# A change to a kernel

A Trainium2 kernel in Tile for eight cores. Each change is traced through the code before it is run; then its result is given, and at the end why.

## The inputs

From the reference program:

~~~python
D_MODEL = 1024
BATCH = 1
SEQ = 1024
DEPTH = 1
GRID_W = 64
D_MIX = D_MODEL
GDN_WIDTH = D_MIX // 2
NA_WIDTH = D_MIX - GDN_WIDTH
GDN_HEAD_DIM = 128
GDN_HEADS = GDN_WIDTH // GDN_HEAD_DIM
NA_HEAD_DIM = 64
NA_HEADS = NA_WIDTH // NA_HEAD_DIM
CONV_WIDTH = 5
GDN_CHUNK = 64
GDN_CONV_CH = 3 * GDN_WIDTH
NA_WIN_R = 8
NA_WIN_C = 16
NA_QBLK_C = 16
NA_KSPAN_C = NA_QBLK_C + NA_WIN_C
D_FF = 4 * D_MODEL
DEEPNORM_ALPHA = (2 * DEPTH) ** 0.25
DEEPNORM_BETA = (8 * DEPTH) ** -0.25
LN_EPS = 1e-5
RMS_EPS = 1e-6
SPLIT_POINTS = (3 * GDN_WIDTH, 4 * GDN_WIDTH, 4 * GDN_WIDTH + 2 * GDN_HEADS, 4 * GDN_WIDTH + 4 * GDN_HEADS)
D_IN = 4 * GDN_WIDTH + 4 * GDN_HEADS + 3 * NA_WIDTH
kernel_name = "hybrid_gdn_natten_deepnorm_encoder"
_first_inputs = setup_float32
_narrow_inputs = setup_float32
~~~

The reference program's inputs, by name, type and shape, before any split over the cores:

~~~text
x: bfloat16 [1, 1024, 1024]
ln_in_g: bfloat16 [1024]
ln_in_b: bfloat16 [1024]
w_in: bfloat16 [1, 1024, 3600]
conv_w: bfloat16 [1, 5, 1536]
a_log: bfloat16 [1, 2, 4]
dt_bias: bfloat16 [1, 2, 4]
gdn_norm_g: bfloat16 [1, 128]
rpb: bfloat16 [1, 8, 15, 31]
na_norm_g: bfloat16 [1, 64]
w_out: bfloat16 [1, 1024, 1024]
ln1_g: bfloat16 [1, 1024]
ln1_b: bfloat16 [1, 1024]
w1: bfloat16 [1, 1024, 4096]
b1: bfloat16 [1, 4096]
w2: bfloat16 [1, 4096, 1024]
b2: bfloat16 [1, 1024]
ln2_g: bfloat16 [1, 1024]
ln2_b: bfloat16 [1, 1024]
~~~

## The kernel

This version passes the check below.

~~~python
import math
from contextlib import ExitStack
import ml_dtypes
import numpy as np
import concourse.bass as bass
from concourse import mybir
from concourse import replica_groups as rgp
F32 = mybir.dt.float32
BF = mybir.dt.bfloat16
ACT = mybir.ActivationFunctionType
ALU = mybir.AluOpType
AX = mybir.AxisListType
PSUM = bass.MemoryType.PSUM
T = 1024
D = 1024
NT = 8
ALPHA = 2 ** 0.25
LN_EPS = 1e-5
RMS_EPS = 1e-6
NEGBIG = -1e30
PAD = 160
RL1 = 2 * PAD + 465
SPANS = (0, 8, 24, 32)
def input_shard_spec():
    return {}
def _na_valid(own_reversed):
    t = np.arange(T)
    act = T - 1 - t if own_reversed else t
    r, c = act // 64, act % 64
    r0 = np.clip(r - 4, 0, 8)
    c0 = np.clip(c - 8, 0, 48)
    rv = (r[None, :] >= r0[:, None]) & (r[None, :] < r0[:, None] + 8)
    cv = (c[None, :] >= c0[:, None]) & (c[None, :] < c0[:, None] + 16)
    return rv & cv
def _na_masks():
    out = np.zeros((2, 128, 3, 384), np.float32)
    for d in range(2):
        v = _na_valid(bool(d))
        for ti, j in enumerate((0, 1, 3)):
            q = np.arange(8)[:, None] * 64 + 16 * j + np.arange(16)[None, :]
            k = np.arange(12)[:, None] * 64 + SPANS[j] + np.arange(32)[None, :]
            m = v[q.reshape(-1)][:, k.reshape(-1)]
            assert (m.sum(1) == 128).all()
            out[d, :, ti, :] = np.where(m, 0.0, NEGBIG)[::-1]
    return out.reshape(2, 128, 3 * 384)
NROW = 50
def _consts():
    i = np.arange(128)
    eye = np.eye(128)
    perm = np.stack([eye, eye[::-1]])
    lv = np.zeros((128, 7, 128))
    for n in range(7):
        b = 1 << n
        s, c = i[:, None], i[None, :]
        lv[:, n, :] = -1.0 * ((s // (2 * b) == c // (2 * b)) & ((s // b) % 2 == 0) & ((c // b) % 2 == 1))
    neg = np.where(i[None, :] < i[:, None], -30000.0, 0.0)
    nw = np.zeros((128, 256))
    nw[:64, :128] = 1.0 / 64
    nw[64:, :128] = RMS_EPS / 64
    nw[64:, 128:] = 1.0 / 64
    nw[:64, 128:] = RMS_EPS / 64
    tri = (i[:, None] <= i[None, :]).astype(np.float32)
    sl = (i[:, None] > i[None, :]).astype(np.float32)
    cb = np.concatenate([eye, np.ones((128, 128)), tri, sl, neg, eye[::-1], nw, np.full((128, 128), 1.0 / 128),
                         lv.reshape(128, 896)], axis=1)
    cf = np.concatenate([tri, sl, np.ones((128, 128)), eye[::-1]], axis=1)
    rp = np.zeros((2, 15, 15))
    for d in range(2):
        for r in range(15):
            rp[d, r, (r // 5) * 5 + 4 - r % 5 if d == 1 else r] = 1.0
    bf = ml_dtypes.bfloat16
    return cb.astype(bf), cf.astype(np.float32), perm.astype(bf), rp.astype(bf)
def kernel(tc, ins, outs):
    with ExitStack() as st:
        _body(tc, ins, outs, st)
def _body(tc, ins, outs, st):
    nc = tc.nc
    pe, act, dve, pool, sp = nc.tensor, nc.scalar, nc.vector, nc.gpsimd, nc.sync
    GROUPS = [list(range(8))]
    cb, cf, perm, rp = _consts()
    h_cb = nc.inline_tensor(cb, name="k_cb")
    h_cf = nc.inline_tensor(cf, name="k_cf")
    h_perm = nc.inline_tensor(perm, name="k_perm")
    h_rp = nc.inline_tensor(rp, name="k_rp")
    h_mask = nc.inline_tensor(_na_masks().astype(ml_dtypes.bfloat16), name="k_mask")
    NCB = cb.shape[1]
    ET = mybir.EngineType
    pre0 = act.preload_act_table_set("natural_log_exp_and_others")
    pid = nc.partition_id()
    dr = pid // 4
    hd = pid % 4
    def pl(name, side, bufs=1, stack=None, **kw):
        return (stack or st).enter_context(tc.tile_pool(name=name, bufs=bufs, side=side, **kw))
    ps = st.enter_context(tc.tile_pool(name="ps", bufs=1, space=PSUM))
    P1 = pl("persist", "left")
    WB = pl("wbuf", "left", bufs=3)
    projst, mixst, lnst = ExitStack(), ExitStack(), ExitStack()
    EA = pl("early", "left", stack=projst)
    MB = pl("mixb", "right", stack=mixst)
    LN = pl("lnin", "right", stack=lnst)
    TAGS = {"A": 2, "G": 4, "N": 1, "O": 1}
    def bank(name, dt=F32, tag="A"):
        return ps.tile([128, 512 if dt == F32 else 1024], dt, name=name, tag=tag, bufs=TAGS[tag])
    def v3(ap, c=128):
        return ap.rearrange("p (a c) -> p a c", c=c)
    def v2(ap):
        return ap.rearrange("p a c -> p (a c)")
    def bc(ap, n=128):
        return ap.unsqueeze(2).to_broadcast([128, ap.shape[1], n])
    x = ins["x"][0]
    w_in = ins["w_in"][0]
    cbt = P1.tile([128, NCB], BF, name="cbt")
    eye, ones_b, tri_b, sl_b, neg, flip = [cbt[:, 128 * i:128 * i + 128] for i in range(6)]
    nwt = cbt[:, 768:1024]
    mean_b = cbt[:, 1024:1152]
    lvm = cbt[:, 1152:2048]
    cft = P1.tile([128, 512], F32, name="cft")
    tri, sl, ones_f, flip_f = [cft[:, 128 * i:128 * i + 128] for i in range(4)]
    pm = P1.tile([128, 128], BF, name="pm")
    rowsA = P1.tile([16, 128], BF, name="rowsA")
    rowsC = P1.tile([15, 128], BF, name="rowsC")
    rows = P1.tile([NROW, 128], BF, name="rows")
    perm_rows = P1.tile([15, 15], BF, name="perm_rows")
    al2 = P1.tile([128, 16], BF, name="al2")
    WQ, WK, WV, WNQ, WNK, WNV, WAB = [128 * i for i in range(7)]
    wraw = EA.tile([128, 8, 784], BF, name="wraw")
    spq = [None]
    in_manual = [False]
    def after(ins, other):
        tc.add_manual_dep(ins.ins, other.ins.name, mybir.DependencyInfo(mybir.DependencyClass.Sync, mybir.DependencyReason.DATA), reason="order of loads")
    def spd(out, in_):
        if spq[0] is None or in_manual[0]:
            spq[0] = sp.dma_start(out=out, in_=in_)
        else:
            with tc.issue_after(spq[0].ins):
                spq[0] = sp.dma_start(out=out, in_=in_)
        return spq[0]
    def wcol(dst, off, width=128):
        spd(wraw[:, :, dst:dst + width], w_in[:, bass.ds(off, width)].rearrange("(k p) f -> p k f", p=128))
    wz = EA.tile([128, 8, 512], BF, name="wz")
    xt = [LN.tile([128, D], BF, name=f"xt{i}") for i in range(6)]
    rps = LN.tile([1, 4 * RL1], BF, name="rps")
    bias = MB.tile([128, 6, 384], BF, name="bias")
    bmask = EA.tile([128, 3, 384], BF, name="bmask")
    strip = nc.dram_tensor("rp_strip", [2 * RL1], BF)
    dj = nc.dram_tensor("rp_cols", [2, 3, 16, 19, 32], BF)
    Zt = [[MB.tile([128, 4, 128], BF, name=f"Z{n}_{h}") for h in range(2)] for n in range(1, 7)]
    wlt = [[MB.tile([128, 4, 128], BF, name=f"wl{n}_{h}") for h in range(2)] for n in range(1, 7)]
    eye4 = eye.unsqueeze(1).to_broadcast([128, 4, 128])
    def const(name, v):
        t = P1.tile([128, 1], F32, name=name)
        dve.memset(t[:], v)
        return t
    def x_load(i):
        spd(xt[i][:], x[bass.ds(dr * ((7 - 2 * i) * 128) + i * 128, 128), :])
    def early_loads():
        act.dma_start(out=cbt[:, 0:1152], in_=h_cb[:, 0:1152])
        act.dma_start(out=rowsA[0:8, :], in_=ins["ln_in_g"].rearrange("(k p) -> k p", p=128))
        act.dma_start(out=rowsA[8:16, :], in_=ins["ln_in_b"].rearrange("(k p) -> k p", p=128))
        act.dma_start(out=al2[:, 0:8], in_=ins["a_log"].rearrange("a b c -> (a b c)").partition_broadcast(128))
        act.dma_start(out=al2[:, 8:16], in_=ins["dt_bias"].rearrange("a b c -> (a b c)").partition_broadcast(128))
        x_load(0)
        spd(pm[:], h_perm[bass.ds(dr, 1)].rearrange("a p f -> (a p) f"))
        x_load(1)
        x_load(2)
        x_load(3)
        x_load(4)
        spd(wraw[:, :, WAB:WAB + 16], w_in[:, 2048:2064].rearrange("(k p) f -> p k f", p=128))
        x_load(5)
        wcol(WK, hd * 128 + 512)
        wcol(WV, hd * 128 + 1024)
        wcol(WQ, hd * 128)
        spd(cft[:], h_cf[:, :])
        spd(cbt[:, 1152:NCB], h_cb[:, 1152:NCB])
        spd(v2(bmask[:]), h_mask[bass.ds(dr, 1)].rearrange("a p f -> (a p) f"))
        wcol(WNK, hd * 128 + 2576)
        wcol(WNQ, hd * 128 + 2064)
        wcol(WNV, hd * 128 + 3088)
        spd(wz[:], w_in[:, 1536:2048].rearrange("(k p) f -> p k f", p=128))
    def vec_dmas():
        for s in (1, 2, 0):
            pool.dma_start(out=rowsC[5 * s:5 * s + 5, :], in_=ins["conv_w"][0, :, bass.ds(hd * 128 + s * 512, 128)])
        pool.dma_start(out=perm_rows[:], in_=h_rp[bass.ds(dr, 1)].rearrange("a p f -> (a p) f"))
        src = ins["rpb"].rearrange("l h r c -> l h (r c)")[0, bass.ds(hd * 2, 2), :]
        pool.dma_start(out=v3(rps[:], RL1)[:, 0:2, PAD:PAD + 465], in_=src.unsqueeze(0))
        pool.dma_start(out=rows[0:1, :], in_=ins["gdn_norm_g"][:, :])
    def vec_dmas2():
        pool.dma_start(out=rows[1:33, :], in_=ins["b1"][0].rearrange("(k p) -> k p", p=128))
        pool.dma_start(out=rows[33:34, 0:64], in_=ins["na_norm_g"][:, :])
        pool.dma_start(out=rows[33:34, 64:128], in_=ins["na_norm_g"][:, :])
        pool.dma_start(out=rows[34:42, :], in_=ins["ln1_g"][0].rearrange("(k p) -> k p", p=128))
        pool.dma_start(out=rows[42:50, :], in_=ins["ln1_b"][0].rearrange("(k p) -> k p", p=128))
    def flip_rpb():
        r4 = v3(rps[:], RL1)
        pool.tensor_copy(out=r4[:, 2:4, PAD:PAD + 465], in_=r4[:, 0:2, PAD:PAD + 465][:, :, ::-1])
        spd(strip[:].unsqueeze(0), rps[0:1, bass.ds(dr * 2 * RL1, 2 * RL1)])
    def dj_dmas():
        a0 = strip[:]
        for h in range(2):
            for ti, sh in enumerate((0, 8, 16)):
                spd(dj[h, ti], bass.AP(a0.tensor, h * RL1 + PAD - sh, [[1, 16], [31, 19], [1, 32]]))
    bias_last = []
    def bias_dmas():
        dj0 = dj[:]
        for h in range(2):
            for ti in range(3):
                bias_last.append(spd(bias[:, h * 3 + ti, :], bass.AP(dj0.tensor, (h * 3 + ti) * 16 * 608, [[32, 8], [608, 16], [1, 384]])))
    def part(ap, n, odd):
        return ap.rearrange("p i (m two b) -> p i m two b", two=2, b=1 << n)[:, :, :, odd, :]
    def zinit():
        for n in range(1, 7):
            for h in range(2):
                pool.tensor_copy(out=part(Zt[n - 1][h][:], n, 1), in_=part(eye4, n, 1))
    def wlinit():
        for n in range(1, 7):
            for h in range(2):
                pool.memset(part(wlt[n - 1][h][:], n, 0), 0.0)
    cols = P1.tile([128, 65], F32, name="cols")
    colsb = P1.tile([128, 15], BF, name="colsb")
    cols1a = P1.tile([128, 16], F32, name="cols1a")
    dg = EA.tile([128, 15, 128], BF, name="dg")
    def taps():
        pcols = bank("pcols", tag="N")
        pe.matmul(pcols[:, 0:15], lhsT=rowsC[:], rhs=perm_rows[:], start=True, stop=True)
        dve.tensor_copy(out=colsb[:], in_=pcols[:, 0:15])
        for s in (1, 2, 0):
            pool.tensor_tensor(out=dg[:, 5 * s:5 * s + 5, :], in0=eye.unsqueeze(1).to_broadcast([128, 5, 128]),
                               in1=colsb[:, 5 * s:5 * s + 5].unsqueeze(2).to_broadcast([128, 5, 128]), op=ALU.mult)
    def other_cols():
        pcols = bank("pcols2", tag="N")
        pe.matmul(pcols[:, 0:NROW], lhsT=rows[:], rhs=eye[0:NROW, 0:NROW], start=True, stop=True)
        dve.tensor_copy(out=cols[:, 15:65], in_=pcols[:, 0:NROW])
        dve.tensor_scalar(out=cols1a[:], in0=cols[:, 49:65], scalar1=ALPHA, scalar2=None, op0=ALU.mult)
    colsA = P1.tile([128, 16], F32, name="colsA")
    xT = EA.tile([128, 8, 768], BF, name="xT")
    mvs, rss, pts = {}, {}, {}
    def ln_stats(i):
        mv = LN.tile([128, 2], F32, name=f"mv{i}")
        bs = LN.tile([128, 2, 6], F32, name=f"bs{i}")
        rs = LN.tile([128, 1], F32, name=f"rs{i}")
        dve.bn_stats(out=bs[:, 0, :], in_=xt[i][:, 0:512])
        dve.bn_stats(out=bs[:, 1, :], in_=xt[i][:, 512:1024])
        dve.bn_aggr(out=mv[:], in_=bs[:])
        if i == 5:
            rv = LN.tile([128, 1], F32, name="rv5")
            dve.tensor_scalar(out=rv[:], in0=mv[:, 1:2], scalar1=LN_EPS, scalar2=None, op0=ALU.add)
            pool.tensor_tensor(out=rs[:], in0=rv[:], in1=mhalf[:], op=ALU.pow)
            mvs[i], rss[i] = mv, rs
            return
        act.activation(out=rs[:], in_=mv[:, 1:2], func=ACT.Ln, bias=epsln[:])
        act.activation(out=rs[:], in_=rs[:], func=ACT.Exp, scale=-0.5)
        mvs[i], rss[i] = mv, rs
    def ln_stats_act(i):
        mv = LN.tile([128, 2], F32, name=f"mv{i}")
        rs = LN.tile([128, 1], F32, name=f"rs{i}")
        jk = LN.tile([128, D], BF, name="jk", tag="jk", bufs=1)
        act.activation(out=jk[:], in_=xt[i][:], func=ACT.Copy, scale=-1.0 / D, accum_out=mv[:, 0:1])
        act.activation(out=jk[:], in_=xt[i][:], func=ACT.Square, bias=mv[:, 0:1], accum_out=mv[:, 1:2])
        act.activation(out=rs[:], in_=mv[:, 1:2], func=ACT.Ln, scale=1.0 / D, bias=epsln[:])
        act.activation(out=rs[:], in_=rs[:], func=ACT.Exp, scale=-0.5)
        mvs[i], rss[i] = mv, rs
        negated.add(i)
    negated = set()
    def ln_apply_a(i):
        xn = LN.tile([128, D], BF, name="xn", tag="xn", bufs=4)
        dve.tensor_scalar(out=xn[:], in0=xt[i][:], scalar1=mvs[i][:, 0:1], scalar2=rss[i][:], op0=ALU.add if i in negated else ALU.subtract, op1=ALU.mult)
        xns[i] = xn
    xns = {}
    def ln_apply(i):
        ln_apply_a(i)
        ln_apply_t(i)
    def ln_apply_t(i):
        xn = xns[i]
        gp, a = i // 4, i % 4
        if a == 0:
            pts[gp] = [bank(f"pt{gp}{m}", BF, tag=tg) for m, tg in enumerate("GGGG" if gp == 0 else "AA")]
        w = 512 if gp == 0 else 256
        per = 2 if gp == 0 else 4
        for k in range(8):
            o = (k % per) * w + a * 128
            pe.transpose(pts[gp][k // per][:, o:o + 128], xn[:, k * 128:(k + 1) * 128], pm[:])
    def ln_evac(gp, k, on_act):
        w = 512 if gp == 0 else 256
        per = 2 if gp == 0 else 4
        src = pts[gp][k // per][:, (k % per) * w:(k % per) * w + w]
        o = xT[:, k, gp * 512:gp * 512 + w]
        if on_act:
            act.activation(out=o, in_=src, func=ACT.Identity, scale=colsA[:, k:k + 1], bias=colsA[:, 8 + k:9 + k])
        else:
            dve.tensor_scalar(out=o, in0=src, scalar1=colsA[:, k:k + 1], scalar2=colsA[:, 8 + k:9 + k], op0=ALU.mult, op1=ALU.add)
    def proj(off, lo, n, tag="A"):
        p = bank("pj", tag=tag)
        for m, k in enumerate((0, 2, 1, 4, 3, 5, 6, 7)):
            pe.matmul(p[:, 0:n], lhsT=wraw[:, k, off:off + 128], rhs=xT[:, k, lo:lo + n], start=(m == 0), stop=(m == 7))
        return p
    hx = [EA.tile([128, 516], BF, name=f"hx{s}") for s in range(3)]
    own = [MB.tile([128, 512], BF, name=f"own{s}") for s in range(3)]
    snd = [MB.tile([128, 512], BF, name=f"snd{s}") for s in range(3)]
    rcv = [MB.tile([128, 512], BF, name=f"rcv{s}") for s in range(3)]
    abx = P1.tile([128, 4, 16], F32, name="abx")
    ext = P1.tile([128, 4, 16], F32, name="ext")
    gbt = P1.tile([128, 4, 16], F32, name="gbt")
    nea = P1.tile([128, 8], F32, name="nea")
    gbo = P1.tile([128, 2, 4], F32, name="gbo")
    absel = P1.tile([128, 4, 2], F32, name="absel")
    absnd = P1.tile([128, 4, 2], F32, name="absnd")
    abrcv = P1.tile([128, 4, 2], F32, name="abrcv")
    SEC = (WQ, WK, WV)
    def ab_prep():
        act.activation(out=nea[:], in_=al2[:, 0:8], func=ACT.Exp)
    def ab_proj():
        p = bank("pab", tag="O")
        for i in range(4):
            for k in range(8):
                pe.matmul(p[:, i * 16:(i + 1) * 16], lhsT=xT[:, k, i * 128:(i + 1) * 128], rhs=wraw[:, k, WAB:WAB + 16], start=(k == 0), stop=(k == 7))
        pab = v3(p[:, 0:64], 16)
        dve.tensor_tensor(out=abx[:, :, 0:8], in0=pab[:, :, 0:8], in1=al2[:, 8:16].unsqueeze(1).to_broadcast([128, 4, 8]), op=ALU.add)
        dve.tensor_scalar(out=ext[:, :, 8:16], in0=pab[:, :, 8:16], scalar1=-1.0, scalar2=80.0, op0=ALU.mult, op1=ALU.min)
        dve.scalar_tensor_tensor(out=ext[:, :, 0:8], in0=abx[:, :, 0:8], scalar=-1.0, in1=abx[:, :, 0:8], op0=ALU.mult, op1=ALU.min)
    def ab_act():
        act.activation(out=ext[:], in_=ext[:], func=ACT.Exp)
        act.activation(out=abx[:, :, 8:16], in_=ext[:, :, 0:8], func=ACT.Ln, bias=1.0)
    def ab_fin():
        dve.tensor_scalar(out=gbt[:, :, 8:16], in0=ext[:, :, 8:16], scalar1=1.0, scalar2=None, op0=ALU.add)
        dve.reciprocal(out=gbt[:, :, 8:16], in_=gbt[:, :, 8:16])
        dve.scalar_tensor_tensor(out=gbt[:, :, 0:8], in0=abx[:, :, 0:8], scalar=0.0, in1=abx[:, :, 8:16], op0=ALU.max, op1=ALU.add)
        dve.scalar_tensor_tensor(out=gbt[:, :, 0:8], in0=gbt[:, :, 0:8], scalar=-1.0, in1=nea[:].unsqueeze(1).to_broadcast([128, 4, 8]), op0=ALU.mult, op1=ALU.mult)
        peer = hd + 4 - dr * 4
        for e in range(2):
            dve.tensor_copy(out=absel[:, :, e:e + 1], in_=gbt[:, :, bass.ds(peer + 8 * e, 1)])
        for e in range(2):
            dve.tensor_copy(out=gbo[:, e, :], in_=gbt[:, :, bass.ds(pid + 8 * e, 1)].rearrange("p a b -> p (a b)"))
    def ab_flip():
        p = bank("pabf", tag="O")
        pe.matmul(p[:, 0:8], lhsT=flip_f, rhs=absel[:].rearrange("p a b -> p (a b)"), start=True, stop=True)
        dve.tensor_copy(out=absnd[:], in_=v3(p[:, 0:8], 2)[:, ::-1, :])
    def section_proj(s):
        p = proj(SEC[s], 0, 512, tag="G")
        if s == 1:
            dve.tensor_copy(out=hx[s][:, 2:514], in_=p[:])
        else:
            act.copy(out=hx[s][:, 2:514], in_=p[:])
    xh2 = EA.tile([128, 8, 2], BF, name="xh2")
    def halo_x():
        for m in range(2):
            o = xh2[:, 4 * m:4 * m + 4, :]
            g_, b_ = [colsA[:, c + 4 * m:c + 4 * m + 4].unsqueeze(2).to_broadcast([128, 4, 2]) for c in (0, 8)]
            t = EA.tile([128, 4, 2], F32, name=f"xh2f{m}")
            dve.tensor_tensor(out=t[:], in0=v3(pts[1][m][:], 256)[:, :, 0:2], in1=g_, op=ALU.mult)
            dve.tensor_tensor(out=o, in0=t[:], in1=b_, op=ALU.add)
    def halos():
        p = bank("phalo", tag="N")
        for s in (1, 2, 0):
            for k in range(8):
                pe.matmul(p[:, 2 * s:2 * s + 2], lhsT=wraw[:, k, SEC[s]:SEC[s] + 128], rhs=xh2[:, k, :], start=(k == 0), stop=(k == 7))
        for s in (1, 2, 0):
            dve.tensor_copy(out=hx[s][:, 514:516], in_=p[:, 2 * s:2 * s + 2])
    silu = {}
    def section_conv(s):
        p = bank("pconv", tag="G")
        for tap in range(5):
            pe.matmul(p[:], lhsT=dg[:, 5 * s + tap, :], rhs=hx[s][:, tap:tap + 512], start=(tap == 0), stop=(tap == 4))
        act.activation(out=own[s][:], in_=p[:], func=ACT.Silu)
        silu[s] = dve.tensor_copy(out=snd[s][:], in_=own[s][:, ::-1])
    GBL = {}
    def sm(name, n=4, dt=F32):
        return P1.tile([128, n], dt, name=name)
    bet, exs, ngc, Es, egs = {}, {}, {}, {}, {}
    gtm = [[MB.tile([128, 4, 128], BF, name=f"gt{h}{m}", tag=f"gt{m}", bufs=1) for m in range(2)] for h in range(2)]
    def gates0(h, g, beta):
        ghb, glo = sm(f"ghb{h}", 4, BF), sm(f"glo{h}")
        first = dve.tensor_copy(out=ghb[:], in_=g)
        dve.tensor_tensor(out=glo[:], in0=g, in1=ghb[:], op=ALU.subtract)
        for i in range(4):
            dve.tensor_scalar(out=gtm[h][0][:, i, :], in0=tri_b, scalar1=g[:, i:i + 1], scalar2=None, op0=ALU.mult)
        for i in range(4):
            dve.tensor_scalar(out=gtm[h][1][:, i, :], in0=tri_b, scalar1=glo[:, i:i + 1], scalar2=None, op0=ALU.mult)
        bet[h] = beta
        return first
    def gates1(h, g):
        pgc = bank("pgc", tag="O")
        pe.matmul(pgc[:, 0:4], lhsT=tri, rhs=g, start=True, stop=True)
        pe.matmul(pgc[:, 4:8], lhsT=sl, rhs=g, start=True, stop=True)
        pe.matmul(pgc[:, 8:12], lhsT=ones_f, rhs=g, start=True, stop=True)
        ex, negc = sm(f"ex{h}", 12), sm(f"negc{h}")
        E_, eg = MB.tile([128, 4, 128], BF, name=f"E{h}"), MB.tile([128, 4, 128], BF, name=f"eg{h}")
        gh, gl = v2(gtm[h][0][:]), v2(gtm[h][1][:])
        p = bank("pdt", tag="G")
        pe.matmul(p[:], lhsT=sl_b, rhs=gh, start=True, stop=False)
        pe.matmul(p[:], lhsT=sl_b, rhs=gl, start=False, stop=False)
        pe.matmul(v3(p[:]), lhsT=eye, rhs=neg.unsqueeze(1).to_broadcast([128, 4, 128]), start=False, stop=True)
        act.activation(out=ex[:], in_=pgc[:, 0:12], func=ACT.Exp)
        act.activation(out=v2(E_[:]), in_=p[:], func=ACT.Exp)
        p = bank("pgb", tag="G")
        pe.matmul(p[:], lhsT=ones_b, rhs=gh, start=True, stop=False)
        pe.matmul(p[:], lhsT=ones_b, rhs=gl, start=False, stop=True)
        last = act.activation(out=v2(eg[:]), in_=p[:], func=ACT.Exp)
        dve.tensor_scalar(out=negc[:], in0=ex[:, 0:4], scalar1=-1.0, scalar2=None, op0=ALU.mult)
        exs[h], ngc[h], Es[h], egs[h] = ex, negc, E_, eg
        return last
    OWN = P1.tile([128, 8, 128], BF, name="OWN")
    xaT = P1.tile([128, 8, 128], BF, name="xaT")
    zs = P1.tile([128, 512], BF, name="zs")
    def own_tokens():
        own_tile = nc.s_assert_within(hd + dr * (3 - hd * 2), 0, 3)
        pool.tensor_copy(out=OWN[:], in_=xT[:].rearrange("p k (a c) -> p k a c", c=128)[:, :, bass.ds(own_tile, 1), :].rearrange("p k a c -> p k (a c)"))
    zc = P1.tile([128, 512], F32, name="zc")
    ze = P1.tile([128, 512], F32, name="ze")
    def gate_mm():
        pz = bank("pz", tag="G")
        for e in range(4):
            for k in range(8):
                pe.matmul(pz[:, e * 128:(e + 1) * 128], lhsT=wz[:, k, e * 128:(e + 1) * 128], rhs=OWN[:, k, :], start=(k == 0), stop=(k == 7))
        act.copy(out=zc[:], in_=pz[:])
        pool.tensor_scalar(out=ze[:], in0=zc[:], scalar1=-80.0, scalar2=None, op0=ALU.max)
    def gate_act(m):
        if m == 0:
            act.activation(out=ze[:], in_=ze[:], func=ACT.Exp, scale=-1.0)
        elif m == 1:
            act.activation(out=ze[:], in_=ze[:], func=ACT.Ln, bias=1.0)
        else:
            act.activation(out=ze[:], in_=ze[:], func=ACT.Exp, scale=-1.0)
    def ch(s, n):
        return own[s][:, n * 128:(n + 1) * 128] if n < 4 else rcv[s][:, (n - 4) * 128:(n - 3) * 128]
    def hs_(s, h):
        return own[s][:] if h == 0 else rcv[s][:]
    ss = P1.tile([128, 16], F32, name="ss")
    bp, kds, rinv = sm("bp", 8), sm("kds", 8), sm("rinv", 8)
    rk = sm("rk", 8)
    sqs = {}
    def sumsq_a(s, h):
        sq = sqs[s, h] = MB.tile([128, 512], BF, name="sq", tag="sq", bufs=2)
        dve.tensor_tensor(out=sq[:], in0=hs_(s, h), in1=hs_(s, h), op=ALU.mult)
    def sumsq_b(s, h, col):
        sq = sqs[s, h]
        p = bank("pss", tag="N")
        for i in range(4):
            pe.matmul(p[:, i:i + 1], lhsT=sq[:, i * 128:(i + 1) * 128], rhs=ones_b[:, 0:1], start=True, stop=True)
        dve.tensor_scalar(out=ss[:, col:col + 4], in0=p[:, 0:4], scalar1=RMS_EPS if s == 1 else 0.0, scalar2=None, op0=ALU.add)
    def sumsq(s, h, col):
        sumsq_a(s, h)
        sumsq_b(s, h, col)
    pkk = {}
    def start_a(h):
        c4 = slice(4 * h, 4 * h + 4)
        dve.reciprocal(out=bp[:, c4], in_=ss[:, c4])
        dve.tensor_tensor(out=bp[:, c4], in0=bp[:, c4], in1=bet[h], op=ALU.mult)
    def start_kk(h):
        p = pkk[h] = bank("pkk", tag="G")
        for i in range(4):
            pe.matmul(p[:, i * 128:(i + 1) * 128], lhsT=ch(1, 4 * h + i), rhs=ch(1, 4 * h + i), start=True, stop=True)
    vT = MB.tile([128, 12, 64], BF, name="vT")
    def na_v():
        p = proj(WNV, 0, 512, tag="G")
        act.copy(out=v2(vT[:, 0:8, :]), in_=p[:])
    epsln = const("epsln", LN_EPS)
    epso = const("epso", 128.0 * RMS_EPS * RMS_EPS)
    mhalf = const("mhalf", -0.5)
    in_manual[0] = True
    reg = ExitStack()
    reg.enter_context(tc.manual_schedule())
    if True:
        early_loads()
        dve.memset(rps[:], 0.0)
        for s in range(3):
            dve.memset(hx[s][:, 0:2], 0.0)
        vec_dmas()
        wlinit()
        zinit()
        pcolA = bank("pcolA", tag="A")
        pe.matmul(pcolA[:, 0:16], lhsT=rowsA[:], rhs=eye[0:16, 0:16], start=True, stop=True)
        dummy = bank("dummy", tag="O")
        def warm(n):
            for _ in range(n):
                pe.matmul(dummy[:], lhsT=eye, rhs=cbt[:, 0:512], start=True, stop=True)
        warm(8)
        ln_stats(0)
        dve.tensor_copy(out=colsA[:], in_=pcolA[:, 0:16])
        ln_stats(1)
        ln_apply(0)
        warm(2)
        ln_stats_act(2)
        ln_stats(3)
        ln_apply(1)
        warm(3)
        ln_stats(4)
        ln_apply(2)
        ln_apply(3)
        flip_rpb()
        taps()
        warm(1)
        ab_prep()
        for k in (0, 1, 4, 5):
            ln_evac(0, k, False)
        for k in (2, 3, 6, 7):
            ln_evac(0, k, True)
        own_tokens()
        vec_dmas2()
        section_proj(1)
        ab_proj()
        ab_act()
        section_proj(2)
        act.preload_act_table_set("silu_and_others")
        ln_apply(4)
        halo_x()
        ab_fin()
        section_proj(0)
        ab_flip()
        halos()
        ln_stats(5)
        section_conv(1)
        gates0(0, gbo[:, 0, :], gbo[:, 1, :])
        section_conv(2)
        sumsq_a(1, 0)
        section_conv(0)
        dj_dmas()
        bias_dmas()
        pre2 = act.preload_act_table_set("natural_log_exp_and_others")
    def peer_of(arm, rank):
        src = rgp.logical_to_physical_core_id(arm.logical)
        dst = rgp.logical_to_physical_core_id(arm.logical - arm.logical % 8 + rank)
        return rgp.CoreAddress.from_physical(dst), rgp.get_dma_mask_from_physical(src, dst)
    with tc.collective(replica_groups=GROUPS, shared_outs=[abrcv[:]] + [r_[:] for r_ in rcv], sems=4, stream="pair", alternate_barrier_sems=True) as cc:
        cnt = None
        for arm in tc.SwitchCoreId([ET.Pool], n=128):
            to, mask = peer_of(arm, arm.logical % 8 ^ 4)
            assert cnt in (None, bin(mask).count("1"))
            cnt = bin(mask).count("1")
            kw = dict(pid=to.pnc, routing_id=to.rid, dma_engine_mask=mask)
            cc.remote_dma(abrcv[:], absnd[:], remote_sem=cc.sems[3], **kw)
            for s in (1, 2, 0):
                cc.remote_dma(rcv[s][:], snd[s][:], remote_sem=cc.sems[s], **kw)
        cc.wait_inc(cc.sems[3], cnt, acquire=[abrcv[:]])
        for s in (1, 2, 0):
            cc.wait_inc(cc.sems[s], cnt, acquire=[rcv[s][:]])
    rcvd = P1.tile([128, 1], BF, name="rcvd")
    wout = P1.tile([128, 8, 1024], BF, name="wout")
    w1v = ins["w1"][0].rearrange("(k p) f -> p k f", p=128)
    w2v = ins["w2"][0].rearrange("(k p) f -> p k f", p=128)
    w1c, w2c = [], []
    def load_w(P, which, c):
        if which == 1:
            t = P.tile([128, 8, 512], BF, name=f"w1c{c}", tag="wc")
            spd(t[:], w1v[:, :, c * 512:(c + 1) * 512])
            w1c.append(t)
        else:
            t = P.tile([128, 4, 1024], BF, name=f"w2c{c}", tag="wc")
            spd(t[:], w2v[:, 4 * c:4 * c + 4, :])
            w2c.append(t)
    gb1 = [abrcv[:, :, e:e + 1].rearrange("p a b -> p (a b)") for e in range(2)]
    gates0(1, gb1[0], gb1[1])
    sumsq_a(1, 1)
    gates1(0, gbo[:, 0, :])
    sumsq_b(1, 0, 0)
    start_kk(0)
    start_a(0)
    gates1(1, gb1[0])
    sumsq_b(1, 1, 4)
    start_kk(1)
    start_a(1)
    gate_mm()
    ln_apply_a(5)
    ln_apply_t(5)
    lnst.close()
    GB = pl("gdn", "right", stack=mixst, reuse_waits="tile")
    def t1k(name, **kw):
        return GB.tile([128, 4, 128], BF, name=name, **kw)
    def lev(n):
        return lvm[:, n * 128:(n + 1) * 128].unsqueeze(1).to_broadcast([128, 4, 128])
    def pp(ap, n):
        return ap.rearrange("p (i m b) -> p i m b", i=4, b=1 << n)
    wt = [t1k(f"wt{h}") for h in range(2)]
    X = [t1k(f"X{h}") for h in range(2)]
    XT = [t1k(f"XT{h}") for h in range(2)]
    kd = [t1k(f"kd{h}") for h in range(2)]
    pq = [t1k(f"pq{h}") for h in range(2)]
    qd = [t1k(f"qd{h}") for h in range(2)]
    igl = [t1k(f"igl{h}") for h in range(2)]
    MT = [t1k(f"MT{h}") for h in range(2)]
    QP = [t1k(f"QP{h}") for h in range(2)]
    r = [GB.tile([128, 4, 256], BF, name=f"r{h}") for h in range(2)]
    uw = [GB.tile([128, 4, 256], BF, name=f"uw{h}") for h in range(2)]
    def start_wt(h):
        p = pkk[h]
        for i in range(4):
            dve.scalar_tensor_tensor(out=wt[h][:, i, :], in0=p[:, i * 128:(i + 1) * 128], scalar=bp[:, 4 * h + i:4 * h + i + 1],
                                     in1=Es[h][:, i, :], op0=ALU.mult, op1=ALU.mult)
        dve.tensor_tensor(out=XT[h][:], in0=wt[h][:], in1=lev(0), op=ALU.mult)
        dve.tensor_tensor(out=XT[h][:], in0=XT[h][:], in1=eye4, op=ALU.add)
        for n in range(1, 7):
            e = dve if n in (1, 2) else pool
            e.tensor_tensor(out=part(wlt[n - 1][h][:], n, 1), in0=part(wt[h][:], n, 1), in1=part(lev(n), n, 1), op=ALU.mult)
    def start_x(h):
        p = bank("pxt", BF, tag="G")
        for i in range(4):
            pe.transpose(p[:, i * 128:(i + 1) * 128], XT[h][:, i, :], eye)
        act.copy(out=X[h][:], in_=v3(p[:, 0:512]))
    def lz(n, h):
        Z = Zt[n - 1][h]
        p = bank("pZ", tag="G")
        pe.matmul(pp(p[:, 0:256], n), lhsT=eye, rhs=part(eye4, n, 0), start=True, stop=False)
        for i in range(4):
            pe.matmul(p[:, i * 64:(i + 1) * 64].rearrange("p (m b) -> p m b", b=1 << n), lhsT=wlt[n - 1][h][:, i, :], rhs=part(X[h][:], n, 0)[:, i], start=False, stop=(i == 3))
        act.copy(out=part(Z[:], n, 0), in_=pp(p[:, 0:256], n))
    def lx(n, h):
        Z = Zt[n - 1][h]
        if n < 6:
            px = bank("pX", tag="G")
            for i in range(4):
                pe.matmul(px[:, i * 64:(i + 1) * 64].rearrange("p (m b) -> p m b", b=1 << n), lhsT=XT[h][:, i, :], rhs=part(Z[:], n, 0)[:, i], start=True, stop=True)
            dve.tensor_copy(out=part(X[h][:], n, 0), in_=pp(px[:, 0:256], n))
        p = bank("pXT", tag="G")
        for i in range(4):
            pe.matmul(p[:, i * 64:(i + 1) * 64].rearrange("p (m b) -> p m b", b=1 << n), lhsT=Z[:, i, :], rhs=part(XT[h][:], n, 1)[:, i], start=True, stop=True)
        act.copy(out=part(XT[h][:], n, 1), in_=pp(p[:, 0:256], n))
    def keys(h):
        c4 = slice(4 * h, 4 * h + 4)
        dve.tensor_tensor(out=kds[:, c4], in0=bp[:, c4], in1=exs[h][:, 4:8], op=ALU.mult)
        act.activation(out=rk[:, c4], in_=ss[:, c4], func=ACT.Ln)
        act.activation(out=rinv[:, c4], in_=rk[:, c4], func=ACT.Exp, scale=0.5)
        p = bank("pkt", BF)
        p2 = bank("pvt", BF)
        for i in range(4):
            pe.transpose(p[:, i * 128:(i + 1) * 128], ch(1, 4 * h + i), eye)
        for i in range(4):
            pe.transpose(p2[:, i * 128:(i + 1) * 128], ch(2, 4 * h + i), eye)
        dve.tensor_tensor(out=r[h][:, :, 128:256], in0=v3(p[:, 0:512]), in1=bc(ngc[h][:]), op=ALU.mult)
        for i in range(4):
            act.activation(out=r[h][:, i, 0:128], in_=p2[:, i * 128:(i + 1) * 128], func=ACT.Copy, scale=rinv[:, 4 * h + i:4 * h + i + 1])
        dve.tensor_tensor(out=kd[h][:], in0=v3(p[:, 0:512]), in1=bc(kds[:, c4]), op=ALU.mult)
    def queries(h):
        p = bank("pkq", tag="G")
        for i in range(4):
            pe.matmul(p[:, i * 128:(i + 1) * 128], lhsT=ch(1, 4 * h + i), rhs=ch(0, 4 * h + i), start=True, stop=True)
        for i in range(4):
            dve.scalar_tensor_tensor(out=pq[h][:, i, :], in0=p[:, i * 128:(i + 1) * 128], scalar=bp[:, 4 * h + i:4 * h + i + 1],
                                     in1=Es[h][:, i, :], op0=ALU.mult, op1=ALU.mult)
        pool.tensor_tensor(out=v2(qd[h][:]), in0=hs_(0, h), in1=v2(egs[h][:]), op=ALU.mult)
        pool.tensor_tensor(out=igl[h][:], in0=eye4, in1=bc(exs[h][:, 8:12]), op=ALU.mult)
    def fin_uw(h):
        for i2 in range(2):
            p = bank("puw", tag="GA"[h])
            for a in range(2):
                i = 2 * i2 + a
                pe.matmul(p[:, a * 256:(a + 1) * 256], lhsT=XT[h][:, i, :], rhs=r[h][:, i, :], start=True, stop=True)
            o = uw[h][:, 2 * i2:2 * i2 + 2, :]
            (act.copy if i2 == 0 else dve.tensor_copy)(out=o, in_=v3(p[:], 256))
    def fin_mq(h):
        p = bank("pM", tag="GA"[h])
        for i in range(4):
            pe.matmul(p[:, i * 128:(i + 1) * 128], lhsT=uw[h][:, i, 128:256], rhs=kd[h][:, i, :], start=True, stop=True)
        dve.tensor_tensor(out=MT[h][:], in0=v3(p[:]), in1=igl[h][:], op=ALU.add)
        p = bank("pQ", tag="GA"[h])
        for i in range(4):
            pe.matmul(p[:, i * 128:(i + 1) * 128], lhsT=uw[h][:, i, 128:256], rhs=pq[h][:, i, :], start=True, stop=True)
        dve.tensor_tensor(out=QP[h][:], in0=v3(p[:]), in1=qd[h][:], op=ALU.add)
    SGW = 132
    cmb = GB.tile([128, 8, SGW + 128], BF, name="cmb")
    sg = cmb[:, :, 0:SGW]
    nas = cmb[:, :, SGW:SGW + 128]
    def slot(n):
        return bass.ds(dr * (7 - 2 * n) + n, 1)
    scan = {"S": None}
    def scan_chunk(n):
        h, i = n // 4, n % 4
        if i == 0:
            scan["b"] = [bank("pSa", tag="G"), bank("pSb", tag="G")], [bank("poa", tag="G"), bank("pob", tag="G")]
        pS, pO = scan["b"]
        c = slice((i // 2) * 128, (i // 2) * 128 + 128)
        pSn, pon = pS[i % 2], pO[i % 2]
        S = scan["S"]
        if n < NT - 1:
            pe.matmul(pSn[:, c], lhsT=kd[h][:, i, :], rhs=uw[h][:, i, 0:128], start=True, stop=(n == 0))
            if n > 0:
                pe.matmul(pSn[:, c], lhsT=MT[h][:, i, :], rhs=S[:], start=False, stop=True)
        pe.matmul(pon[:, c], lhsT=uw[h][:, i, 0:128], rhs=pq[h][:, i, :], start=True, stop=(n == 0))
        if n > 0:
            pe.matmul(pon[:, c], lhsT=S[:], rhs=QP[h][:, i, :], start=False, stop=True)
        if n < NT - 1:
            S = GB.tile([128, 128], BF, name="S", tag="S", bufs=3)
            act.copy(out=S[:], in_=pSn[:, c])
            scan["S"] = S
        o = sg[:, slot(n), 0:128].rearrange("p a c -> p (a c)")
        dve.tensor_copy(out=o if n < 4 else o[:, ::-1], in_=pon[:, c])
    nq = MB.tile([128, 4, 128], BF, name="nq")
    nk = MB.tile([128, 12, 64], BF, name="nk")
    vblk = MB.tile([128, 3, 4, 128], BF, name="vblk")
    vx = MB.tile([128, 12, 256], BF, name="vx")
    ona = GB.tile([128, 512], BF, name="ona")
    onav = v3(ona[:], 64)
    def na_bias():
        for h in range(2):
            for ti in range(3):
                pool.tensor_tensor(out=bias[:, 3 * h + ti, :], in0=bias[:, 3 * h + ti, :], in1=bmask[:, ti, :], op=ALU.add)
    def na_k():
        p = proj(WNK, 0, 512, tag="G")
        act.copy(out=v2(nk[:, 0:8, :]), in_=p[:])
    def na_q():
        p = proj(WNQ, 0, 512)
        act.activation(out=nq[:].rearrange("p j (r c) -> p r j c", c=16), in_=p[:].rearrange("p (r j c) -> p r j c", j=4, c=16), func=ACT.Copy, scale=0.125)
    def na_k2():
        p = proj(WNK, 512, 256)
        act.copy(out=v2(nk[:, 8:12, :]), in_=p[:, 0:256])
    def na_v2():
        p = proj(WNV, 512, 256)
        act.copy(out=v2(vT[:, 8:12, :]), in_=p[:, 0:256])
    def na_vblk():
        for j in range(4):
            pool.tensor_copy(out=vblk[:, :, j, :].rearrange("p b (r c) -> p b r c", c=32),
                            in_=vT[:, :, SPANS[j]:SPANS[j] + 32].rearrange("p (b r) c -> p b r c", r=4))
    def na_vx():
        pool.memset(vx[:, :, 64:192], 1.0)
        for b0, nb in ((0, 8), (8, 4)):
            p = bank("pvx", BF)
            for b in range(nb):
                pe.transpose(p[:, b * 128:(b + 1) * 128], vblk[:, (b0 + b) // 4, (b0 + b) % 4, :], eye)
            pv = v3(p[:, 0:nb * 128])
            cp = act.copy
            cp(out=vx[:, b0:b0 + nb, 0:64], in_=pv[:, :, 0:64])
            cp(out=vx[:, b0:b0 + nb, 192:256], in_=pv[:, :, 64:128])
    po_ = {}
    prs, prts = {}, {}
    def na_sc(s):
        h, j = s // 4, s % 4
        hp = slice(64 * h, 64 * h + 64)
        p = bank("psc", tag="A")
        ti = (0, 1, 1, 2)[j]
        pe.matmul(p[:, 0:384], lhsT=flip, rhs=bias[:, h * 3 + ti, :], start=True, stop=False)
        pe.matmul(p[:, 0:384], lhsT=nq[hp, j, :], rhs=nk[hp, :, SPANS[j]:SPANS[j] + 32], start=False, stop=True)
        nm = GB.tile([128, 1], F32, name="nm", tag="nm", bufs=4)
        dve.tensor_reduce(out=nm[:], in_=p[:, 0:384], axis=AX.X, op=ALU.max, negate=True)
        pr = prs[s] = GB.tile([128, 384], BF, name="pr", tag="pr", bufs=2)
        act.activation(out=pr[:], in_=p[:, 0:384], func=ACT.Exp, bias=nm[:])
    def na_tr(s):
        pr = prs[s]
        pt = bank("ppt", BF, tag="N")
        for b in range(3):
            pe.transpose(pt[:, b * 128:(b + 1) * 128], pr[:, b * 128:(b + 1) * 128], eye)
        prt = prts[s] = GB.tile([128, 384], BF, name="prt", tag="prt", bufs=4)
        dve.tensor_copy(out=prt[:], in_=pt[:, 0:384])
    def na_pv(s):
        h, j = s // 4, s % 4
        if j == 0:
            po_[h] = bank("pno", tag="O")
        po, prt = po_[h], prts[s]
        for b in range(3):
            pe.matmul(po[:, j * 128:(j + 1) * 128], lhsT=vx[:, b * 4 + j, 128 * h:128 * h + 128], rhs=prt[:, b * 128:(b + 1) * 128], start=(b == 0), stop=(b == 2))
    def na_step(s):
        if s < 8:
            na_sc(s)
        if 0 <= s - 1 < 8:
            na_tr(s - 1)
        for d in {2: (0,), 3: (1,), 4: (2,), 5: (3,), 8: (4, 5), 9: (6,), 10: (7,)}.get(s, ()):
            na_pv(d)
    lnn = {}
    def na_norm_a(h, c0, c1):
        po = po_[h]
        sqn = GB.tile([128, 512], BF, name="sqn", tag="sqn", bufs=1)
        act.activation(out=sqn[:, c0:c1], in_=po[:, c0:c1], func=ACT.Square)
        lnn[h, c0] = sqn
    def na_norm_b(h, c0, c1):
        hp = slice(64 * h, 64 * h + 64)
        sqn = lnn[h, c0]
        pn = bank("pns", tag="N")
        pe.matmul(pn[:, c0:c1], lhsT=nwt[:, 128 * h:128 * h + 128], rhs=sqn[:, c0:c1], start=True, stop=True)
        if c0 == 0:
            lnn[h] = GB.tile([128, 512], F32, name="ln_", tag="ln_", bufs=1)
        ln_ = lnn[h]
        act.activation(out=ln_[hp, c0:c1], in_=pn[hp, c0:c1], func=ACT.Ln)
        act.activation(out=ln_[hp, c0:c1], in_=ln_[hp, c0:c1], func=ACT.Exp, scale=-0.5)
    def na_norm_c(h):
        hp = slice(64 * h, 64 * h + 64)
        pv, lv = [t[hp, :].rearrange("p (j r c) -> p r j c", j=4, c=16) for t in (po_[h], lnn[h])]
        for e in range(2):
            o = nas[hp, 0:4, 64 * e:64 * e + 64].rearrange("p a (j c) -> p a j c", c=16)
            dve.tensor_tensor(out=o, in0=pv[:, e::2], in1=lv[:, e::2], op=ALU.mult)
    def na_mirror():
        dve.tensor_copy(out=nas[:, 4:8, :], in_=nas[:, 0:4, :][:, ::-1, :])
    if True:
        start_wt(0)
        start_x(0)
        start_wt(1)
        na_v()
        arrived = dve.tensor_copy(out=rcvd[:], in_=rcv[0][:, 0:1])
        spd(wout[:], ins["w_out"][0].rearrange("(k p) f -> p k f", p=128))
        after(spq[0], arrived)
        for c in range(3):
            load_w(WB, 1, c)
        lz(1, 0)
        start_x(1)
        na_k()
        for k in range(4):
            ln_evac(1, k, False)
            ln_evac(1, 4 + k, True)
        lx(1, 0)
        na_q()
        lz(1, 1)
        sumsq_a(0, 0)
        na_v2()
        lx(1, 1)
        na_vblk()
        lz(2, 0)
        na_k2()
        sumsq_b(0, 0, 8)
        lz(2, 1)
        lx(2, 0)
        keys(0)
        lx(2, 1)
        sumsq_a(0, 1)
        lz(3, 0)
        na_vx()
        sumsq_b(0, 1, 12)
        pool.memset(sg[:, :, 128:SGW], 0.0)
        for n in range(NT):
            pool.tensor_copy(out=sg[:, slot(n), 128:129].rearrange("p a c -> p (a c)"), in_=ss[:, 8 + n:9 + n])
        other_cols()
        na_bias()
    projst.close()
    WB2 = pl("wbuf2", "left", bufs=5, reuse_waits="tile")
    if True:
        for c in range(3, 8):
            load_w(WB2, 1, c)
        lz(3, 1)
        lx(3, 0)
        keys(1)
        lx(3, 1)
        lz(4, 0)
        queries(0)
        na_step(0)
        lz(4, 1)
        lx(4, 0)
        na_step(1)
        lx(4, 1)
        lz(5, 0)
        queries(1)
        na_step(2)
        lz(5, 1)
        lx(5, 0)
        na_step(3)
        lx(5, 1)
        lz(6, 0)
        na_step(4)
        lz(6, 1)
        lx(6, 0)
        fin_uw(0)
        na_step(5)
        lx(6, 1)
        fin_mq(0)
        scan_chunk(0)
        fin_uw(1)
        na_step(6)
        scan_chunk(1)
        fin_mq(1)
        na_norm_a(0, 0, 512)
        na_step(7)
        scan_chunk(2)
        na_norm_b(0, 0, 512)
        scan_chunk(3)
        na_norm_c(0)
        scan_chunk(4)
        na_step(8)
        na_step(9)
        na_step(10)
        scan_chunk(5)
        na_norm_a(1, 0, 512)
        scan_chunk(6)
        na_norm_b(1, 0, 512)
        scan_chunk(7)
        na_norm_c(1)
        na_mirror()
        for g in range(3):
            gate_act(g)
        dve.scalar_tensor_tensor(out=zs[:], in0=zc[:], scalar=cols[:, 15:16], in1=ze[:], op0=ALU.mult, op1=ALU.mult)
    reg.close()
    in_manual[0] = False
    def a2a(dst, src):
        with tc.collective(replica_groups=GROUPS, shared_outs=[dst[:]], sems=1) as cc:
            (recv,) = cc.sems
            inc = cc.remote_dma_broadcast_einops(dst[:], src[:], remote_sem=recv, rearrange="R P S F -> S P R F")
            cc.wait_inc(recv, inc, acquire=[dst[:]])
    rall = P1.tile([128, 8, SGW + 128], BF, name="rall")
    rg = rall[:, :, 0:SGW]
    rna = rall[:, :, SGW:SGW + 128]
    a2a(rall, cmb)
    dve.tensor_scalar(out=xaT[:], in0=OWN[:], scalar1=ALPHA, scalar2=None, op0=ALU.mult)
    ont = P1.tile([128, 4, 128], BF, name="ont")
    osum = P1.tile([128, 512], BF, name="osum")
    dve.tensor_tensor(out=v3(osum[:]), in0=rg[:, 0:4, 0:128], in1=rg[:, 4:8, 0:128], op=ALU.add)
    got = dve.tensor_scalar(out=ont[:], in0=rna[:, bass.ds(dr * 4, 4), :], scalar1=cols[:, 48:49], scalar2=None, op0=ALU.mult)
    mixst.close()
    LB = pl("late", "right", reuse_waits="tile")
    WB3 = pl("wbuf3", "right", bufs=5, reuse_waits="tile")
    g2b = LB.tile([128, D], BF, name="g2b")
    b2b = LB.tile([128, D], BF, name="b2b")
    b2r = LB.tile([1, D], BF, name="b2r")
    for c in range(5):
        load_w(WB3, 2, c)
        if c == 0:
            after(spq[0], got)
    spd(g2b[:], ins["ln2_g"][0].partition_broadcast(128))
    spd(b2b[:], ins["ln2_b"][0].partition_broadcast(128))
    spd(b2r[:], ins["b2"][:, :])
    for c in range(5, 8):
        load_w(WB, 2, c)
    def warm_after(n, ins):
        with tc.issue_after(ins.ins):
            d = bank("warm", tag="A")
            for _ in range(n):
                pe.matmul(d[:], lhsT=eye, rhs=cbt[:, 0:512], start=True, stop=True)
    osq = LB.tile([128, 512], BF, name="osq")
    act.activation(out=osq[:], in_=osum[:], func=ACT.Square)
    ssc = LB.tile([128, 4], BF, name="ssc")
    dve.tensor_scalar(out=ssc[:], in0=rg[:, 0:4, 128:129].rearrange("p a c -> p (a c)"), scalar1=128.0 * RMS_EPS, scalar2=None, op0=ALU.mult)
    p = bank("pos")
    for i in range(4):
        pe.matmul(p[:, i * 128:(i + 1) * 128], lhsT=ssc[:, i:i + 1].to_broadcast([128, 128]), rhs=eye, start=(i == 0), stop=False)
    pe.matmul(p[:], lhsT=mean_b, rhs=osq[:], start=False, stop=True)
    orn = LB.tile([128, 512], BF, name="orn")
    oln = LB.tile([128, 512], F32, name="oln")
    act.activation(out=oln[:], in_=p[:], func=ACT.Ln, bias=epso[:])
    act.activation(out=orn[:], in_=oln[:], func=ACT.Exp, scale=-0.5)
    ozg = LB.tile([128, 512], BF, name="ozg")
    dve.tensor_tensor(out=ozg[:], in0=osum[:], in1=zs[:], op=ALU.mult)
    og = LB.tile([128, 512], BF, name="og")
    dve.tensor_tensor(out=og[:], in0=ozg[:], in1=orn[:], op=ALU.mult)
    pm1 = [bank("pm1a", tag="O"), bank("pm1b", tag="N")]
    for hf in range(2):
        for kk in range(4):
            pe.matmul(pm1[hf][:, kk * 128:(kk + 1) * 128], lhsT=xaT[:, 4 * hf + kk, :], rhs=eye, start=(kk == 0), stop=False)
    for hf in range(2):
        for m in range(4):
            pe.matmul(pm1[hf][:], lhsT=ont[:, m, :], rhs=wout[:, 4 + m, hf * 512:(hf + 1) * 512], start=False, stop=False)
    for hf in range(2):
        for m in range(4):
            pe.matmul(pm1[hf][:], lhsT=og[:, m * 128:(m + 1) * 128], rhs=wout[:, m, hf * 512:(hf + 1) * 512], start=False, stop=(m == 3))
    def norm_stats(banks, nm):
        bs = LB.tile([128, 2, 6], F32, name=f"bs{nm}")
        mv = LB.tile([128, 2], F32, name=f"mv{nm}")
        rs = LB.tile([128, 1], F32, name=f"rs{nm}")
        for hf in range(2):
            dve.bn_stats(out=bs[:, hf, :], in_=banks[hf][:])
        dve.bn_aggr(out=mv[:], in_=bs[:])
        act.activation(out=rs[:], in_=mv[:, 1:2], func=ACT.Ln, bias=epsln[:])
        act.activation(out=rs[:], in_=rs[:], func=ACT.Exp, scale=-0.5)
        return mv, rs
    mv1, rs1 = norm_stats(pm1, "1")
    xh = LB.tile([128, D], BF, name="xh")
    nmr = LB.tile([128, 1], F32, name="nmr")
    dve.tensor_scalar(out=nmr[:], in0=mv1[:, 0:1], scalar1=rs1[:], scalar2=-1.0, op0=ALU.mult, op1=ALU.mult)
    dve.tensor_scalar(out=xh[:, 0:512], in0=pm1[0][:], scalar1=mv1[:, 0:1], scalar2=rs1[:], op0=ALU.subtract, op1=ALU.mult)
    act.activation(out=xh[:, 512:1024], in_=pm1[1][:], func=ACT.Identity, scale=rs1[:], bias=nmr[:])
    x1T = LB.tile([128, 8, 128], BF, name="x1T")
    x1a = LB.tile([128, 8, 128], BF, name="x1a")
    px = [bank("px1", BF), bank("px2", BF)]
    for k in (0, 4, 1, 5, 2, 6, 3, 7):
        pe.transpose(px[k // 4][:, (k % 4) * 128:(k % 4) * 128 + 128], xh[:, k * 128:(k + 1) * 128], pm[:])
    for k in (0, 4, 1, 5, 2, 6, 3, 7):
        src = px[k // 4][:, (k % 4) * 128:(k % 4) * 128 + 128]
        if k >= 4:
            act.activation(out=x1T[:, k, :], in_=src, func=ACT.Identity, scale=cols[:, 49 + k:50 + k], bias=cols[:, 57 + k:58 + k])
        else:
            dve.tensor_scalar(out=x1T[:, k, :], in0=src, scalar1=cols[:, 49 + k:50 + k], scalar2=cols[:, 57 + k:58 + k], op0=ALU.mult, op1=ALU.add)
    dve.tensor_scalar(out=x1a[:], in0=x1T[:], scalar1=ALPHA, scalar2=None, op0=ALU.mult)
    hT = LB.tile([128, 32, 128], BF, name="hT")
    for c in range(8):
        p = bank("pf1", tag="G")
        rl = LB.tile([128, 512], F32, name="rl", tag="rl", bufs=3)
        for f in range(4):
            for k in range(8):
                pe.matmul(p[:, f * 128:(f + 1) * 128], lhsT=w1c[c][:, k, f * 128:(f + 1) * 128], rhs=x1T[:, k, :], start=(k == 0), stop=(k == 7))
        for f in range(4):
            fs = slice(f * 128, (f + 1) * 128)
            act.activation(out=rl[:, fs], in_=p[:, fs], func=ACT.Relu, bias=cols[:, 16 + 4 * c + f:17 + 4 * c + f])
        dve.tensor_tensor(out=hT[:, 4 * c:4 * c + 4, :].rearrange("p a c -> p (a c)"), in0=rl[:], in1=rl[:], op=ALU.mult)
    pm2 = [bank("pm2a", tag="O"), bank("pm2b", tag="N")]
    for hf in range(2):
        pe.matmul(pm2[hf][:], lhsT=ones_b[0:1, :], rhs=b2r[0:1, hf * 512:(hf + 1) * 512], start=True, stop=False)
        for kk in range(4):
            pe.matmul(pm2[hf][:, kk * 128:(kk + 1) * 128], lhsT=x1a[:, 4 * hf + kk, :], rhs=eye, start=False, stop=False)
    for hf in range(2):
        for f in range(32):
            pe.matmul(pm2[hf][:], lhsT=hT[:, f, :], rhs=w2c[f // 4][:, f % 4, hf * 512:(hf + 1) * 512], start=False, stop=(f == 31))
    mv2, rs2 = norm_stats(pm2, "2")
    yt = LB.tile([128, 512], F32, name="yt")
    yb = LB.tile([128, 512], BF, name="yb")
    fin = LB.tile([128, D], BF, name="fin")
    nm2 = LB.tile([128, 1], F32, name="nm2")
    dve.scalar_tensor_tensor(out=yt[:], in0=pm2[0][:], scalar=mv2[:, 0:1], in1=g2b[:, 0:512], op0=ALU.subtract, op1=ALU.mult)
    dve.tensor_scalar(out=nm2[:], in0=mv2[:, 0:1], scalar1=rs2[:], scalar2=-1.0, op0=ALU.mult, op1=ALU.mult)
    act.activation(out=yb[:], in_=pm2[1][:], func=ACT.Identity, scale=rs2[:], bias=nm2[:])
    dve.scalar_tensor_tensor(out=fin[:, 0:512], in0=yt[:], scalar=rs2[:], in1=b2b[:, 0:512], op0=ALU.mult, op1=ALU.add)
    dve.tensor_tensor(out=yb[:], in0=yb[:], in1=g2b[:, 512:1024], op=ALU.mult)
    dve.tensor_tensor(out=fin[:, 512:1024], in0=yb[:], in1=b2b[:, 512:1024], op=ALU.add)
    al = LB.tile([128, 8, D], BF, name="al")
    with tc.If(pid == 0):
        sp.dma_start(out=outs[0][0, 0:128, :], in_=fin[:])
    with tc.collective(replica_groups=GROUPS, shared_outs=[al[:]], sems=4, stream="gather", alternate_barrier_sems=True) as cc:
        cnts = {}
        for arm in tc.SwitchCoreId([ET.Pool], n=128):
            me = arm.logical % 8
            if me == 0:
                cc.wait_entry_barrier(synchronizes=[])
                continue
            to, mask = peer_of(arm, 0)
            assert cnts.setdefault(me, bin(mask).count("1")) == bin(mask).count("1")
            for hf in range(4):
                hs = slice(hf * 256, (hf + 1) * 256)
                cc.remote_dma(al[:, me, hs], fin[:, hs], remote_sem=cc.sems[hf], pid=to.pnc, routing_id=to.rid, dma_engine_mask=mask)
        with tc.If(pid == 0):
            for hf in range(4):
                hs = slice(hf * 256, (hf + 1) * 256)
                cc.wait_inc(cc.sems[hf], sum(cnts.values()), acquire=[al[:, 1:8, hs]])
    with tc.If(pid == 0):
        o = outs[0][0].rearrange("(r p) f -> p r f", p=128)
        for hf in range(4):
            hs = slice(hf * 256, (hf + 1) * 256)
            sp.dma_start(out=o[:, 1:8, hs], in_=al[:, 1:8, hs])
~~~

## The check

Each version is built for the chip and then run in the instruction-level simulator with its race detector on. The run must end, and the outputs must be finite and agree with the reference within bounds. A version can fail by a data race, a semaphore race, a deadlock, NaN or inf, wrong values, a read of memory that it has not written, or a refusal by the build. The simulator fills memory that was never written with NaN and refuses most reads of bytes that still belong to an earlier tile. Tile gives a tile its slot at its first write; tiles of one tag take their slots in the order in which the code first writes them, while other ready work may be reordered; a deadlock over slots is found when the kernel is built. The race detector takes semaphore waits and drains, with what follows from them, as order. Queue order serves between TensorE's matmuls and transposes, except in the row-tile case below; on another engine it does not order a compute instruction's write after an earlier compute instruction's read, whatever the distance. It also counts as data races, when nothing orders them, two engines on one PSUM bank and 32-partition quadrant, reads included; two matmuls from different row tiles of one tiling mode into one bank and quadrant; and two Pool instructions in which different Q7 cores both read or both write the same 16 partitions, the cores being counted from each operand's start partition. A wait on an engine's compute instruction covers its earlier compute instructions. Most reads of SBUF or PSUM bytes last written under another tensor's name are refused, padding included.

## Change 1, to the kernel above

~~~diff
--- before.py
+++ after.py
@@ -676,6 +676,9 @@
         pe.matmul(pon[:, c], lhsT=uw[h][:, i, 0:128], rhs=pq[h][:, i, :], start=True, stop=(n == 0))
         if n > 0:
             pe.matmul(pon[:, c], lhsT=S[:], rhs=QP[h][:, i, :], start=False, stop=True)
+        if n < 4:
+            for w_ in range(2):
+                pe.matmul(pon[:, 256:512], lhsT=eye, rhs=cbt[:, 0:256], start=True, stop=True)
         if n < NT - 1:
             S = GB.tile([128, 128], BF, name="S", tag="S", bufs=3)
             act.copy(out=S[:], in_=pSn[:, c])
@@ -848,28 +851,31 @@
         fin_mq(0)
         scan_chunk(0)
         fin_uw(1)
+        na_norm_a(0, 0, 512)
         na_step(6)
         scan_chunk(1)
+        na_norm_b(0, 0, 512)
         fin_mq(1)
-        na_norm_a(0, 0, 512)
         na_step(7)
         scan_chunk(2)
-        na_norm_b(0, 0, 512)
+        na_norm_c(0)
         scan_chunk(3)
-        na_norm_c(0)
+        na_step(8)
         scan_chunk(4)
-        na_step(8)
         na_step(9)
         na_step(10)
+        na_norm_a(1, 0, 512)
         scan_chunk(5)
-        na_norm_a(1, 0, 512)
+        na_norm_b(1, 0, 512)
         scan_chunk(6)
-        na_norm_b(1, 0, 512)
+        na_norm_c(1)
         scan_chunk(7)
-        na_norm_c(1)
         na_mirror()
         for g in range(3):
             gate_act(g)
+        wd = bank("wd", tag="A")
+        for _ in range(10):
+            pe.matmul(wd[:], lhsT=eye, rhs=cbt[:, 0:512], start=True, stop=True)
         dve.scalar_tensor_tensor(out=zs[:], in0=zc[:], scalar=cols[:, 15:16], in1=ze[:], op0=ALU.mult, op1=ALU.mult)
     reg.close()
     in_manual[0] = False
~~~

### Trace

1. Hunks in order.
 - `scan_chunk`: for `n < 4`, two matmuls of `eye` by `cbt[:, 0:256]` into `pon[:, 256:512]`. These are banks poa and pob, tag G with 4 slots.
 - Calls: `na_norm_a(0)` moves before `na_step(6)`, `na_norm_b(0)` after `scan_chunk(1)`, `na_norm_c(0)` after `scan_chunk(2)`. `na_step(8)` moves before `scan_chunk(4)`. The norm calls for h=1 each move one chunk earlier. Touched: `po_` (tag O, 1 slot), `pns`/`ppt` (tag N, 1 slot), `sqn` and `ln_` (1 buffer each), and `nas`.
 - Tail: new PSUM tile `wd`, tag A (2 slots), ten matmuls, no reader.

2. Do the added matmuls spoil the scan sums? `c` starts at `(i // 2) * 128`, so results take columns 0:128 (i=0,1) or 128:256 (i=2,3). The added output takes 256:512 of a 512-column fp32 bank, so no data overlaps. `start=True` clears the accumulate bits of the whole bank, which would damage an open group.
 - n=0: pon has one matmul with `stop=True`; the added pair follows.
 - n=1: start into pob, then `lhsT=S[:]` with `stop=True`, then the added pair.
 - n=3: same on pob, columns 128:256.
 
 Each group is closed before the pair, and the next group in that bank begins with `start=True`. The Trainium skill's PSUM page says that a clear touches bits and leaves data, so earlier columns keep their values. The state group is in pSa/pSb, other banks.

3. Can DVE read poa while PE writes its columns 256:512? The read `in_=pon[:, c]` comes after the pair in code, in the same bank and all quadrants. Overlap of addresses alone would give no wait on the pair. Tile serializes any same-bank pair of two engines within a tensor, so the copy waits for the second added matmul. In the other direction, n=2 writes poa after the n=0 copy read it; its first matmul takes that wait and the pair follows it on PE. All are full 128-row operands, so no row-tile conflict arises, and PSUM writes land in issue order.

4. Slots of tag G. At n=0 pSa and poa are first written, at n=1 pSb and pob; the pair is never the first write. At n=4 four new tiles are requested, and the old ones end with the n=2 and n=3 copies, all earlier in code. The moved `na_step(8)` uses only N and O between them. Nothing waits on a later instruction.

5. Does `na_norm_a(0)` read all of `po_[0]`? It reads columns 0:512. The table in `na_step` gives `2: (0,), 3: (1,), 4: (2,), 5: (3,)`, and step 5 runs just before `scan_chunk(0)`. All four column blocks are written before the new place of the call.

6. Is the one slot of tag O free for h=1? `pno` for h=1 is first written in `na_pv(4)`, at step 8. The last reader of `po_[0]` is `na_norm_c(0)`, now after `scan_chunk(2)`; step 8 comes after `scan_chunk(3)`. That closes it. For h=1, `na_pv(7)` is in step 10 and `na_norm_a(1)` follows it.

7. Tag N runs ppt(5) in step 6, pns(0) after chunk 1, ppt(6) in step 7, ppt(7) in step 8, then pns(1) after chunk 5. Each is read (`prt` copy, or Ln) before the next is written. `sqn` of h=1 waits for the matmul of `na_norm_b(0)`, and `ln_` of h=1 for the reads in `na_norm_c(0)`; both are earlier. `prt` has 4 buffers: prt(7) takes the place of prt(3), consumed in step 5, while 4 to 6 stay live until steps 8 and 9.

8. `na_norm_c` reads `po_[h]` on DVE after the ACT Square read it. The DVE input `ln_` comes from a later ACT instruction, so that wait covers the Square. `na_mirror` still follows both `na_norm_c` calls. The scan writes columns 0:128 of `cmb`, `nas` columns 132:260. The chunk 4 operands `uw[1]`, `MT[1]` and `QP[1]` come from `fin_uw(1)` and `fin_mq(1)`, still earlier; the tag A sequence puw, psc(6), pM, pQ, psc(7) is unchanged.

9. `wd`: the previous A tiles pQ and psc(7) have readers (`QP[1]`, `pr`) earlier in code, so a slot frees. `cbt[:, 0:512]` lies in the first load, 0:1152, and is finite. Output is 512 fp32, one bank. Nothing reads `wd`; the next A tile, `pos`, starts its group with `start=(i == 0)`, and its i=1..3 matmuls overwrite cleared columns.

10. No fault was found. The riskiest access is the added write to a bank that DVE then reads; it closes by the same-bank serialization around `in_=pon[:, c]`, and the sums by `stop=True` before the pair. The forecast is a pass.

Verdict before the run: it passes the check (chance of passing: 95 in 100).

### Result

The version passed the check.

## Why change 1 passed

A near version deadlocked:

~~~text
concourse.bass_interp.DeadlockException: Deadlock detected!
Tile pab_439 (needed by I-440, InstMatmult from kernel.py::315) is waiting for a slot of tag 'O' of pool 'ps' (bufs=1); all of that tag's slots are held by dummy_272.
If the tiles on a line above must be live at the same time, raise bufs= for their tag or give some of them another tag.
Core 0, ins I-441, InstMatmult from kernel.py::315 deadlocked waiting for instruction I-440, InstMatmult from kernel.py::315 to start in instruction I-441
Core 0, ins I-442, InstMatmult from kernel.py::315 deadlocked waiting for instruction I-441, InstMatmult from kernel.py::315 to start in instruction I-442
[cut]
~~~

From that version to this one:

~~~diff
--- before.py
+++ after.py
@@ -677,4 +677,7 @@
         if n > 0:
             pe.matmul(pon[:, c], lhsT=S[:], rhs=QP[h][:, i, :], start=False, stop=True)
+        if n < 4:
+            for w_ in range(2):
+                pe.matmul(pon[:, 256:512], lhsT=eye, rhs=cbt[:, 0:256], start=True, stop=True)
         if n < NT - 1:
             S = GB.tile([128, 128], BF, name="S", tag="S", bufs=3)
@@ -871,5 +874,7 @@
         for g in range(3):
             gate_act(g)
-        warm(10)
+        wd = bank("wd", tag="A")
+        for _ in range(10):
+            pe.matmul(wd[:], lhsT=eye, rhs=cbt[:, 0:512], start=True, stop=True)
         dve.scalar_tensor_tensor(out=zs[:], in0=zc[:], scalar=cols[:, 15:16], in1=ze[:], op0=ALU.mult, op1=ALU.mult)
     reg.close()
~~~

The easiest place to break was the ten warm-up matmuls at the tail, through the tile they write. Tag O has one slot (`"O": 1`). `dummy = bank("dummy", tag="O")` takes it early. In this version its last writer is `warm(1)` before `ab_prep()`, so the slot is free when `ab_proj` first writes `pab`.

The near version's tail was `warm(10)`, which writes `dummy` again after the tag O tiles that come between (`pab`, `pabf`, `pgc`, `pno`). A tile is released only after all its accessors, so `dummy` would hold the slot until the tail. The tail's matmuls are behind `pab`'s in TensorE order. The message reports the wait: `pab_439`, needed by I-440, waits for tag 'O' (bufs=1), held by `dummy_272`; I-441 waits for I-440.

`wd = bank("wd", tag="A")` removes that late accessor. `wd` takes one of tag A's two slots, whose earlier tiles `pQ` and `psc` of step 7 have readers already written in the code; `pos`, `px1` and `px2` follow it in that tag.

The deciding rule, release after all accessors, comes from Tile's rules; the one slot of tag O is in the code and the message. The pair added in `scan_chunk` does not touch tag O.

On a chip. No chip run of this version is shown, and a pass in the simulator leaves that open.

The trace in hindsight. The forecast was right. Step 9 decided the point that the near run tests: `wd` has its own tile in tag A, and the readers of `pQ` and `psc(7)` come earlier in code. Step 5 is loose in one place: `na_step(5)` does not run just before `scan_chunk(0)`, since `lx(6, 1)` and `fin_mq(0)` stand between them; its conclusion holds. The trace did not set the late tile against `dummy`, the contrast the near run shows, and step 10 ranked the `pon` write as riskiest instead; step 3 closes that write by same-bank serialization. The pass settles for the checker the moved norm calls, the single slots of tags O and N, and the added pair in poa and pob. No step rested on left-out lines.

To carry over. When warm-up matmuls are added late in a kernel, check which tile they write: reusing an early tile keeps its slot held until that late write, and with one slot the first tile of that tag written in between deadlocks if the late matmuls are held behind it in TensorE order, as here under `tc.manual_schedule()`.
